# A change to a kernel

A Trainium2 kernel in Tile. Each change is traced through the code before it is run; then its result is given, and at the end why.

## The inputs

From the reference program:

~~~python
D_MODEL = 1024
BATCH = 1
SEQ = 512
DEPTH = 1
GRID_W = 64
CTX_LEN = 256
MIX_WIDTH = D_MODEL
RWKV_WIDTH = MIX_WIDTH // 2
HEAD_SIZE = 64
RWKV_HEADS = RWKV_WIDTH // HEAD_SIZE
FNET_WIDTH = MIX_WIDTH - RWKV_WIDTH
FNET_GROUPS = 8
FNET_GROUP_W = FNET_WIDTH // FNET_GROUPS
DECAY_LORA = 64
ICLR_LORA = 64
GATE_LORA = 128
N_DIR = 2
SHIFT_WIDTH = 3 * RWKV_WIDTH + N_DIR * (DECAY_LORA + ICLR_LORA + GATE_LORA)
IN_WIDTH = SHIFT_WIDTH + FNET_WIDTH
N_EXPERTS = 32
TOP_K = 4
D_FF = D_MODEL
SWIGLU_LIMIT = 7.0
SWIGLU_ALPHA = 1.702
EXPERT_BLOCK = 128
DEEPNORM_ALPHA = (2.0 * DEPTH) ** 0.25
DEEPNORM_BETA = (8.0 * DEPTH) ** -0.25
LN_EPS = 1e-5
GN_EPS = 64e-5
kernel_name = "hybrid_rwkv7_fnet_moe_prefix_dit_layer"
~~~

The reference program's inputs, by name, type and shape:

~~~text
x: float32 [1, 512, 1024]
c: float32 [1, 1024]
ctx: float32 [1, 256, 1024]
c_ctx: float32 [1024]
ln0_g: float32 [1024]
ln0_b: float32 [1024]
w_ada: float32 [1, 1024, 6144]
b_ada: float32 [1, 6144]
w_in: float32 [1, 1024, 2560]
mu_shift: float32 [1, 2048]
w0: float32 [1, 2, 512]
w2_decay: float32 [1, 2, 64, 512]
a0: float32 [1, 2, 512]
a2_iclr: float32 [1, 2, 64, 512]
g2_gate: float32 [1, 2, 128, 512]
r_k: float32 [1, 2, 8, 64]
k_k: float32 [1, 512]
k_a: float32 [1, 512]
gn_g: float32 [1, 512]
gn_b: float32 [1, 512]
w_fno: float32 [1, 8, 64, 64]
b_fno: float32 [1, 8, 64]
w_out: float32 [1, 1024, 1024]
ln1_g: float32 [1, 1024]
ln1_b: float32 [1, 1024]
w_router: float32 [1, 1024, 32]
b_router: float32 [1, 32]
w1: float32 [1, 32, 1024, 2048]
b1: float32 [1, 32, 2048]
w2: float32 [1, 32, 1024, 1024]
b2: float32 [1, 32, 1024]
ln2_g: float32 [1, 1024]
ln2_b: float32 [1, 1024]
~~~

## The kernel

This version passes the check below. Parts that the changes do not touch are left out, as marked.

~~~python
import math
from contextlib import ExitStack
import numpy as np
import concourse.bass as bass
import concourse.tile as tile
from concourse import mybir
from concourse._compat import with_exitstack
F32 = mybir.dt.float32
F32R = mybir.dt.float32r
BF16 = mybir.dt.bfloat16
I32 = mybir.dt.int32
U32 = mybir.dt.uint32
AF = mybir.ActivationFunctionType
ALU = mybir.AluOpType
PSUM = bass.MemoryType.PSUM
DRAM = bass.MemoryType.DRAM
T, TC, D = 512, 256, 1024
TA = T + TC
C = 64
NU = TA // C
# ... lines 21 to 23 left out
RW = TC + 2 * T
ALPHA = 2.0 ** 0.25
# ... lines 26 to 29 left out
    at, n = {}, 0
    for name, w in widths:
        at[name] = (n, n + w)
# ... lines 33 to 48 left out
RW = TC + 2 * T
def field(t, i0, n, nm, at=0):
    lat = i0 >= NCU
    (a, w), st = FLD[lat][nm], STEPW[lat]
    o = (i0 - at) * st if lat == (at >= NCU) else NCU * STEPW[0] + (i0 - NCU) * st
    return t[:, o:o + n * st].rearrange("p (i x) -> p i x", x=st)[:, :, a:a + w]
def shape_constants():
# ... lines 56 to 70 left out
    sc = 1.0 / math.sqrt(T)
    for h in range(2):
        tt = (p + 128 * h)[:, None].astype(np.int64)
        fe = (2 * np.arange(129))[None, :]
        fo = (2 * np.arange(128) + 1)[None, :]
        for nm, f in (("e", fe), ("o", fo)):
            a = 2 * np.pi * ((tt * f) % T) / T
            put(fct, FCT, f"c{nm}{h}", np.cos(a) * sc)
            put(fct, FCT, f"s{nm}{h}", np.sin(a) * sc)
    return cst, fct.astype(np.float32)
def columns(i):
    def col(a):
        return np.ascontiguousarray(np.asarray(a).reshape(-1, 128).T)
# ... lines 84 to 87 left out
def row_bcast(ap, n, off=0, parts=128):
    return bass.AP(tensor=ap.tensor, offset=ap.offset + off, ap=[[0, parts], [1, n]])
WAIT = "wait"
def stream(gen, cost):
    return [gen, float(cost), 0.0]
def weave(*streams, until=()):
    live = list(streams)
    while live:
        for s in sorted(live, key=lambda z: z[2] / z[1]):
            try:
                got = next(s[0])
            except StopIteration:
                live.remove(s)
                if until and not any(z is s_ for z in until for s_ in live):
                    return
                break
            if got != WAIT:
                s[2] += got or 1.0
                break
        else:
            raise RuntimeError("every stream waits")
@with_exitstack
def body(ctx, tc, I, out, dbg=None, stop=None):
    nc = tc.nc
    V, A, G, PE, SY = nc.vector, nc.scalar, nc.gpsimd, nc.tensor, nc.sync
    dbg = dbg or {}
    def pool(stack, name, bufs=1, **kw):
        return stack.enter_context(tc.tile_pool(name=name, bufs=bufs, **kw))
    dram = pool(ctx, "dram", space=DRAM)
    pre = ExitStack()
    keep = pool(pre, "keep", side="left")
    pp = pool(pre, "pp", side="left")
    sps, sad = ExitStack(), ExitStack()
    pskv, psp = (pool(sps, n, bufs=b, space=PSUM, side="left") for n, b in (("pskv", 2), ("psp", 1)))
    psa = pool(sad, "psa", bufs=1, space=PSUM, side="left")
    def bank(p):
        return p.tile([128, 512], F32, name="w")
# ... lines 125 to 136 left out
    x0d, h2d, accd = dt("x0d", (T, D)), dt("h2d", (T + 128, D)), dt("accd", (T + 128, D))
    rkvd, fd = dt("rkvd", (6, 128, TA)), dt("fd", (4, 128, T))
    mixd, modd, bond = dt("mixd", (512, T)), dt("modd", (8, 512)), dt("bond", (8, 128, T))
# ... lines 140 to 146 left out
    sgd = [pp.tile([128, T], F32, name=f"sgd{d}") for d in range(2)]
    sil0 = pp.tile([128, 8], F32, name="sil0")
    slo = ExitStack()
    lora = pool(slo, "lora", side="left")
# ... lines 151 to 155 left out
    pa = pool(sa, "pa", side="right")
    psx = pool(sa, "psx", bufs=4, space=PSUM, side="right")
# ... lines 158 to 162 left out
    with ExitStack() as s0:
        px = pool(s0, "px", side="left")
# ... lines 165 to 167 left out
        for j in range(6):
            x = px.tile([128, D], F32, name=f"x{j}")
# ... lines 170 to 172 left out
        A.activation(sg, cols[:, 0:16], AF.Tanh, scale=0.5)
        V.tensor_scalar(sg, sg, 0.5, 0.5, op0=ALU.mult, op1=ALU.add)
# ... lines 175 to 177 left out
        pm = [pj() for _ in range(4)]
        rs = px.tile([128, 6], F32, name="rs6")
        hT = px.tile([128, 8, TA], F32, name="hT")
        for k in range(KD):
# ... lines 182 to 184 left out
            for c0 in (0, 1024):
                wa = px.tile([128, 1024], F32, name="wa", bufs=WAB)
                SY.dma_start(wa, I["w_ada"][0, k * 128:(k + 1) * 128, c0:c0 + 1024])
                for m in range(2):
                    PE.matmul(pm[c0 // 512 + m][0:2], sil[:, k], wa[:, m * 512:(m + 1) * 512], start=(k == 0), stop=(k == KD - 1))
            if k < 6:
# ... lines 191 to 193 left out
                A.activation(rs[:, k:k + 1], mv[:, k, 1:2], AF.Sqrt, bias=epsl, scale=1.0)
                V.reciprocal(rs[:, k:k + 1], rs[:, k:k + 1])
                V.tensor_scalar(xs[k], xs[k], mv[:, k, 0:1], rs[:, k:k + 1], op0=ALU.subtract, op1=ALU.mult)
                o = (k * 128 + TC) % TA
                for h in range(2):
                    pt = bank(pskv)
# ... lines 200 to 203 left out
        for m in range(4):
            row2 = px.tile([2, 512], F32, name="row2", bufs=2)
            if m % 2:
                A.activation(row2, pm[m][0:2, :], AF.Copy)
            else:
                V.tensor_copy(row2, pm[m][0:2, :])
# ... lines 210 to 216 left out
        GB = px.tile([128, 2, 8, 2], F32, name="GB")
        for z, nm in ((0, "g0"), (1, "b0")):
            V.tensor_tensor(GB[:, z], mod[:, 1], cols_of(nm).unsqueeze(2).to_broadcast([128, 8, 2]), op=ALU.mult)
        V.tensor_tensor(GB[:, 1], GB[:, 1], mod[:, 0], op=ALU.add)
        for k in range(KD):
            hf = px.tile([128, TA], F32, name="hf", bufs=3)
            for q, c in enumerate((slice(TC, TA), slice(0, TC))):
                A.activation(hf[:, c], hT[:, k, c], AF.Identity, bias=GB[:, 1, k, q:q + 1], scale=GB[:, 0, k, q:q + 1])
            V.tensor_copy(hhi[:, k], hf)
            V.tensor_tensor(hlo[:, k], hf, hhi[:, k].bitcast(F32), op=ALU.subtract)
# ... lines 227 to 232 stand in the diff
            SY.dma_start(x0d[j * 128:(j + 1) * 128, :], xs[j])
    spb = ExitStack()
    pb = pool(spb, "pb", side="left")
    pad = pool(sad, "pad", side="left")
    Wc = pp.tile([128, 8, NU], F32, name="Wc")
    mc = pp.tile([128, 16, 3], F32, name="mc")
    V.tensor_scalar(mc[:, :, 0], cols_of("mu"), -1.0, 1.0, op0=ALU.mult, op1=ALU.add)
    V.tensor_scalar(mc[:, :, 1], cols_of("mu"), 0.25, None, op0=ALU.mult)
    V.tensor_scalar(mc[:, :, 2], cols_of("mu"), 0.5, None, op0=ALU.mult)
    hw, ha, hk = (pp.tile([128, 8], F32, name=n) for n in ("hw", "ha", "hk"))
# ... lines 243 to 246 left out
    pw = pool(sa, "pw", bufs=2, side="right")
# ... lines 248 to 254 left out
    def project(e, ctx_too, out):
        parts = ((TC, T), (0, TC))[:2 if ctx_too else 1]
        for _, n in parts:
            out.append(pj()[:, :n])
        for k0 in range(0, KD, KW):
            wr = pw.tile([128, KW, 128], F32, name="wr", bufs=RB)
            A.dma_start(wr, I["w_in"][0, k0 * 128:(k0 + KW) * 128, e * 128:(e + 1) * 128].rearrange("(k p) m -> p k m", p=128))
            wh = pw.tile([128, KW, 128], F32R, name="wh", bufs=HB)
            wl = pw.tile([128, KW, 128], F32R, name="wl", bufs=HB)
            A.activation(wh, wr, AF.Copy)
            V.tensor_tensor(wl, wr, wh.bitcast(F32), op=ALU.subtract)
# ... lines 266 to 272 left out
    KW, RB, HB = 4, 3, 3
    def mixed(e, ctx_too, dst):
        ps = []
        yield from project(e, ctx_too, ps)
# ... lines 277 to 281 left out
        A.activation(pl[:, 1:9, 1:65], ps[0].rearrange("p (r c) -> p r c", c=64), AF.Copy)
        A.activation(q[:, TC:], ps[0], AF.Copy, scale=mc[:, e, 0:1])
# ... lines 284 to 287 left out
        V.tensor_tensor(n2, n2, n1, op=ALU.add)
        V.scalar_tensor_tensor(dst[:, off:off + T], n2.rearrange("p a b -> p (a b)"), mc[:, e, 1:2], q[:, TC:],
                               op0=ALU.mult, op1=ALU.add)
        if ctx_too:
            pc_ = padc[i]
            A.activation(pc_[:, 1:257], ps[1], AF.Copy)
            A.activation(q[:, 0:TC], ps[1], AF.Copy, scale=mc[:, e, 0:1])
# ... lines 295 to 297 left out
    done = set()
    Rs = [dict(ct=ct) for ct in range(4)]
    def project_rkv(ct):
        for z, (e, both, nm) in enumerate(((4 + ct, True, "k"), (8 + ct, True, "v"), (ct, False, "r"))):
            n = TA if both else T
            if ct < 2:
                Rs[ct][nm] = pb.tile([128, n], F32, name=nm, bufs=2)
                yield from mixed(e, both, Rs[ct][nm])
# ... lines 306 to 310 left out
        done.add(ct)
    def project_gates():
        for d in range(2):
            yield from mixed(14 + d, False, sgd[d])
            A.activation(sgd[d], sgd[d], AF.Tanh, scale=0.5)
            V.tensor_scalar(sgd[d], sgd[d], 0.5, 0.5, op0=ALU.mult, op1=ALU.add)
            yield 1
    def project_f(ct):
# ... lines 319 to 321 left out
        f = pw.tile([128, T], F32, name="f", bufs=1)
        fr = pw.tile([128, TA], F32, name="q", bufs=1)[:, :T]
        A.activation(fr, p, AF.Copy)
        V.tensor_tensor(f[:, 0:256], fr[:, 0:256], fr[:, 256:512], op=ALU.add)
        V.tensor_tensor(f[:, 256:512], fr[:, 0:256], fr[:, 256:512], op=ALU.subtract)
        SY.dma_start(fd[ct], f)
        yield 1
    WB, AP_ = 4, ()
    def ada_rows():
        for nb in range(8):
            acc = pad.tile([128, 512], F32, name="acc", bufs=2)
            for k in range(KD):
                wr = pad.tile([128, 512], F32, name="war", bufs=WB)
                SY.dma_start(wr, I["w_ada"][0, k * 128:(k + 1) * 128, 2048 + nb * 512:2560 + nb * 512])
                if k == 0:
                    A.activation(acc, wr, AF.Copy, scale=sil0[:, 0:1])
                else:
                    if nb not in AP_:
                        V.scalar_tensor_tensor(acc, wr, sil0[:, k:k + 1], acc, op0=ALU.mult, op1=ALU.add)
                    else:
                        A.activation(wr, wr, AF.Copy, scale=sil0[:, k:k + 1])
                        G.tensor_tensor(acc, acc, wr, op=ALU.add)
                yield 0.125
            p = bank(psa)[0:1]
# ... lines 346 to 349 left out
            SY.dma_start(modd[nb:nb + 1, :], br)
# ... lines 351 to 356 left out
    def narrow(pool_, ps, sq, ntile, prep):
        pn = bank(ps)
# ... lines 359 to 362 left out
        rb = pool_.tile([128, 2 * ntile, 64], F32, name="rb", tag="rb")
        V.tensor_copy(rb, rn.unsqueeze(2).to_broadcast([128, 2 * ntile, 64]))
        res = []
        for a in range(0, ntile, 4):
            n = min(4, ntile - a)
            p = bank(ps)[:, :n * 128]
            for j in range(n):
                PE.transpose(p[:, j * 128:(j + 1) * 128],
                             rb[:, 2 * (a + j):2 * (a + j) + 2, :].rearrange("p a b -> p (a b)"), ident)
# ... lines 372 to 375 left out
    def prepare_kv(R):
        ct = R["ct"]
        while ct not in done:
            yield WAIT
        if ct > 1:
            for z, (nm, n) in enumerate((("k", TA), ("v", TA), ("r", T))):
                R[nm] = pb.tile([128, n], F32, name=nm, bufs=2)
                SY.dma_start(R[nm], rkvd[3 * (ct - 2) + z, :, :n])
        k, v = R["k"], R["v"]
        kkr = tmp("kkr")
        A.activation(kkr, k, AF.Copy, scale=col("kk", ct))
# ... lines 387 to 393 left out
        kkh = R["kkh"] = pb.tile([128, TA], F32, name="kkh", bufs=2)
# ... lines 395 to 399 left out
        for (o, n) in ((TC, T), (0, TC)):
            p = bank(pskv)[:, :n]
# ... lines 402 to 405 left out
        for d in range(2):
            for m0, n in ((0, 2), (2, 4)):
                p = bank(pskv)
# ... lines 409 to 418 left out
        done.add(("kv", ct))
    def prepare(R):
        ct = R["ct"]
        rows = slice(ct * 128, (ct + 1) * 128)
        wr = pb.tile([128, 4, 128], F32, name="lwr", tag="rb")
        wh, wl = (pb.tile([128, 4, 128], F32R, name=n) for n in ("lwh", "lwl"))
        for h in HALF:
            SY.dma_start(wr[h, 0:2], I["w2_decay"][0, :, :, rows].rearrange("d r c -> r d c"))
            SY.dma_start(wr[h, 2:4], I["a2_iclr"][0, :, :, rows].rearrange("d r c -> r d c"))
        A.activation(wh, wr, AF.Copy)
        for d, h in enumerate(HALF):
            V.tensor_tensor(wl[h, d::2], wr[h, d::2], wh[h, d::2].bitcast(F32), op=ALU.subtract)
        sg, cs, th, E, Ei, Lt = ({} for _ in range(6))
        def lora_tanh(z, d, bias, name):
            t = pb.tile([128, TA], F32, name=f"{name}{d}")
            z += d
            for (o, n) in ((TC, T), (0, TC)):
                p = bank(psp)[:, :n]
                PE.matmul(p, wh[:, z], xs4[z][:, o:o + n], start=True, stop=False)
                PE.matmul(p, wl[HALF[d], z], xs4[z][HALF[d], o:o + n], start=False, stop=True)
                A.activation(t[:, o:o + n], p, AF.Tanh, bias=bias, scale=0.5)
# ... lines 440 to 452 left out
        while ("kv", ct) not in done:
            yield WAIT
        r, k, v, kkh = R["r"], R["k"], R["v"], R["kkh"]
# ... lines 456 to 458 left out
        for d in range(2):
            Lt[d] = pb.tile([128, NU // 2, 4, 64], F32, name=f"Lt{d}")
            V.scalar_tensor_tensor(Lt[d][:, :, 1:3, :], pairs(d, th[d]), 1.0, pairs(d, kkh), op0=ALU.add, op1=ALU.mult)
            A.activation(th[d], th[d], AF.Identity, bias=hk[:, 4 + ct:5 + ct], scale=hk[:, ct:ct + 1])
            G.tensor_tensor(th[d], k, th[d], op=ALU.mult)
            E[d], Ei[d] = sg[d], cs[d]
            A.activation(E[d], cs[d], AF.Exp, scale=-DEC)
            A.activation(Ei[d], cs[d], AF.Exp, scale=DEC)
            yield 1
        for d in range(2):
# ... lines 469 to 472 left out
            kkf, Ef = fl(chunks(kkh)), fl(chunks(E[d]))
# ... lines 474 to 485 left out
            for i0, n, o, w in ((0, NCU, 0, 64), (NCU, NU - NCU, TC, 128)):
                SY.dma_start(field(chd[ct], i0, n, f"R{d}"), Rt[:, o:o + n * w].rearrange("p (i c) -> p i c", c=w))
            yield 1
        for d in range(2):
            bk = cs[d][:, 0:T]
            V.scalar_tensor_tensor(bk, r, col("rk", 4 * d + ct), th[d][:, TC:], op0=ALU.mult, op1=ALU.mult)
            p = bank(psp)
# ... lines 493 to 496 left out
        done.add(("prep", ct))
    def products(R):
        ct, E = R["ct"], envs[R["ct"] // 2]
        pc = E.pq
        while ("prep", ct) not in done:
            yield WAIT
        Ma = R["Ma"] = E.pM.tile([128, 4, NU, 64], F32, name="Ma", bufs=2)
# ... lines 504 to 506 left out
        if E.Rbs is None:
            E.Rbs = [pc.tile([128, 4, 2, 128], F32, name=f"Rb{z}") for z in range(E.rb)]
            for t_ in E.Rbs:
                G.memset(t_[HALF[0], :, 1], 0.0)
                G.memset(t_[HALF[1], :, 0], 0.0)
# ... lines 512 to 518 left out
        def turn(s0, d, fl, Lh):
            pt = bank(E.pspr)
# ... lines 521 to 524 left out
            for nm in (f"Mh{d}", f"Mr{d}"):
                if nm in fl:
                    A.dma_start(field(chd[ct], s0, 4, nm), fl[nm])
        def av(s0, fl):
            ps = bank(E.pspr).rearrange("p (i h c) -> p i h c", i=4, h=2)
            for i in range(4):
                for d, u in enumerate(step_chunks(s0 + i)):
                    e = u % 2
                    for p in range(2):
                        PE.matmul(ps[HALF[1 - e], i, p, :], Ma[HALF[e], 2 * p + d, u, :],
                                  Vt[HALF[e], s0 + i, 64 * p:64 * p + 64], start=True, stop=True)
            A.activation(fl["AV"], ps.rearrange("p i h c -> p i (h c)"), AF.Copy)
            A.dma_start(field(chd[ct], s0, 4, "AV"), fl["AV"])
        later = []
        for s0 in range(0, NU, 4):
# ... lines 540 to 543 left out
            for d in range(2):
                for nm in (f"Mr{d}", f"Mh{d}")[not lat:]:
                    fl[nm] = pc.tile([128, 4, 128], F32, name="pk", bufs=E.pk)
                Lu, u0 = Lts[d], u0s[d]
                order = (lambda z: z) if d == 0 else (lambda z: z[:, ::-1])
                Rb = E.Rbs[nR % len(E.Rbs)][:, :, :, 0:w]
                nR += 1
                for p in range(2):
                    SY.dma_start(Rb[HALF[p], :, p], field(chd[ct], s0, 4, f"R{d}")[HALF[p]])
                Lh = pc.tile([128, 4, 128], F32, name="Lh", bufs=E.lh)
# ... lines 554 to 556 left out
                else:
                    for z in range(4):
                        i = s0 + (z if d == 0 else 3 - z)
                        A.activation(Lh[:, z], Lu[:, u0 + z, :], AF.Copy, scale=Wc[:, 2 * ct + d, i:i + 1])
                nz = 256 // w
                for z0 in range(0, 4, nz):
                    ps = E.psb.tile([128, 512], F32, name="big").rearrange("p (z h c) -> p z h c", z=nz, h=2)
                    for z in range(nz):
                        PE.matmul(ps[:, z], Lu[:, u0 + (z0 + z if d == 0 else 3 - z0 - z), :],
                                  Rb[:, z0 + z], start=True, stop=True)
                    ua = u0 + (z0 if d == 0 else 4 - nz - z0)
                    V.tensor_tensor(order(Ma[:, d::2, ua:ua + nz, :].rearrange("p h u c -> p u h c")), ps[:, :, :, 0:64],
                                    msk[0].unsqueeze(1).to_broadcast([128, nz, 2, 64]), op=ALU.mult)
                    if lat:
                        V.tensor_tensor(fl[f"Mr{d}"][:, z0:z0 + nz].rearrange("p z (h c) -> p z h c", h=2), ps[:, :, :, 64:128],
                                        msk[1].unsqueeze(1).to_broadcast([128, nz, 2, 64]), op=ALU.mult)
                    yield nz / 2
                while later:
# ... lines 575 to 577 left out
                yield 1
            fl["AV"] = pc.tile([128, 4, 128], F32, name="pk", bufs=E.pk)
            later.append((av, s0, fl))
        for f, *a in later:
            f(*a)
            yield 1
        done.add(("prod", ct))
    def step_chunks(i):
        return i, (NCU - 1 - i if i < NCU else NU - 1 - (i - NCU))
    def solve(R):
        ct, E = R["ct"], envs[R["ct"] // 2]
# ... lines 589 to 595 stand in the diff
        for q in range(4):
            e = 1 - q // 2
            src = Ma[Q[q], 0:1, e:e + 1, 32 * (q % 2):32 * (q % 2) + 32]
            A.activation(Xc[Q[q]].rearrange("p (a b) t -> p a b t", a=2),
                         bass.AP(tensor=src.tensor, offset=src.offset, ap=[src.ap[0], [8 * 128, 2], [128, 16], [1, 32]]),
                         AF.Copy)
        G.memset(Tm, 0.0)
        G.memset(Tm.rearrange("p t s -> p (t s)")[:, ::33], 1.0)
        V.transpose(X.rearrange("p t s -> p t s"), Xc.rearrange("p u t -> p t u"))
        for s in range(31):
            n, m = 31 - s, s + 1
            tm = pS.tile([128, 256], F32, name="tm", tag=f"tm{z2}")[:, :n * m].rearrange("p (n m) -> p n m", m=m)
            W.tensor_tensor(tm, X[:, s + 1:, s:s + 1].to_broadcast([128, n, m]),
                            Tm[:, s:s + 1, 0:m].to_broadcast([128, n, m]), op=ALU.mult)
            W.tensor_tensor(Tm[:, s + 1:, 0:m], Tm[:, s + 1:, 0:m], tm, op=ALU.add)
# ... lines 611 to 622 stand in the diff
                for hf in range(2):
                    qa, qb, e = Q[2 * hf], Q[2 * hf + 1], 1 - hf
                    for z in range(n):
                        pd, m = divmod(u0 + z, 6)
                        o = slice(z * 32, (z + 1) * 32)
                        if src == 0:
                            PE.matmul(ps[qb, o], Ma[qa, pd, 2 * m + e, 32:64], T1[qa, ix(u0 + z), :], start=True, stop=True)
                        else:
                            PE.matmul(ps[qa, o], Hs[qb, u0 + z, :], TT[qb, ix(u0 + z), 32:64], start=True, stop=True)
                for hf in range(2):
                    qa, qb = Q[2 * hf], Q[2 * hf + 1]
                    if src == 0:
                        A.activation(Hs[qb, u0:u0 + n, :], ps[qb, :n * 32].rearrange("p (u c) -> p u c", c=32), AF.Copy)
                    else:
                        V.tensor_copy(TT[qa, ix(u0):ix(u0) + n, 32:64], ps[qa, :n * 32].rearrange("p (u c) -> p u c", c=32))
                yield 1
        done.add(("solve", ct))
    def chain(g, TT, Ys, Sb, pc, psc):
        S = None
        for i in range(NU):
# ... lines 643 to 649 left out
            def f(nm, win=win, lay=lay):
                return win[:, :, lay[nm][0]:lay[nm][0] + lay[nm][1]]
# ... lines 652 to 654 left out
            if S is not None:
# ... lines 656 to 661 left out
                for d in range(2):
                    for z in range(2):
                        PE.matmul(px[uh[d], z], f(f"R{d}")[:, z, 0:64], S[:, z, d].rearrange("p h c -> p (h c)"),
# ... lines 665 to 671 left out
            for d in range(2):
                for z in range(2):
                    for p in range(2):
                        n = (2 * p + d) * 6 + us[d] // 2
                        PE.matmul(pu[uh[d], z, p], TT[z][uh[d], ix(n), :], X1[uh[d], z, 64 * p:64 * p + 64],
# ... lines 677 to 681 left out
            if i < NU - 1:
                pS = psc.tile([128, 2, 2, 128], F32, name="pS", tag=f"ch{g}")
                for d in range(2):
                    for z in range(2):
                        PE.matmul(pS[:, z, d], f(f"Mh{d}")[:, z], UV[:, z, d], start=True, stop=True)
                Sn = Sb[i % len(Sb)]
                for p in range(2):
                    ps_ = pS[HALF[p], :, :, 64 * p:64 * p + 64]
# ... lines 690 to 693 left out
            if i >= NCU:
                py = psc.tile([128, 2, 2, 64], F32, name="py", tag=f"py{g}")
                for d in range(2):
                    for z in range(2):
                        PE.matmul(py[:, d, z], S[:, z, d].rearrange("p h c -> p (h c)"), f(f"R{d}")[:, z, 64:128],
# ... lines 699 to 707 left out
            done.add(("step", g, i))
            yield 1
    def finish(g, blocks):
        cts = (2 * g, 2 * g + 1)
        four = [(z, d) for z in range(2) for d in range(2)]
        for j, step in blocks:
            while ("step", g, step) not in done or g and ("mix", 0) not in done:
                yield WAIT
            if g not in gate:
                g2 = pf.tile([128, 2, 2, 128], F32, name="g2")
                bon = pf.tile([128, 2, 2, T], F32, name="bon")
# ... lines 719 to 721 left out
                gate[g] = g2, bon
                gate[g] += tuple(pm[g].tile([128, 2, T], F32R, name=f"{n}g{g}") for n in ("mxh", "mxl"))
                for z, k in enumerate(cts):
                    mxh[k], mxl[k] = gate[g][2][:, z], gate[g][3][:, z]
            g2, bon, mh, ml = gate[g]
# ... lines 727 to 730 left out
            pn = bank(psw)
# ... lines 732 to 734 left out
            A.activation(rn, pn[:, 0:8], AF.Sqrt, bias=epsg, scale=1.0 / 64)
            V.reciprocal(rn, rn)
            rb = pf.tile([128, 8, 64], F32, name="rb", bufs=2)
            V.tensor_copy(rb, rn.unsqueeze(2).to_broadcast([128, 8, 64]))
            p = bank(psw)
            for q in range(4):
                PE.transpose(p[:, q * 128:(q + 1) * 128], rb[:, 2 * q:2 * q + 2].rearrange("p a b -> p (a b)"), ident)
# ... lines 742 to 745 left out
            p = bank(psw)
            for q, (z, d) in enumerate(four):
                PE.matmul(p[:, q * 128:(q + 1) * 128], g2[:, z, d], sgd[d][:, tk], start=True, stop=True)
            p = p.rearrange("p (z d t) -> p z d t", z=2, d=2)
            for z, ct in enumerate(cts):
                V.scalar_tensor_tensor(y[:, z], y[:, z], col("gb", ct), p[:, z], op0=ALU.add, op1=ALU.mult)
            m = y[:, :, 0]
            V.tensor_tensor(m, m, y[:, :, 1], op=ALU.add)
            if "mix" in dbg:
                for z, ct in enumerate(cts):
                    SY.dma_start(dbg["mix"][ct * 128:(ct + 1) * 128, tk], m[:, z])
            A.activation(mh[:, :, tk], m, AF.Copy)
# ... lines 758 to 768 stand in the diff
        return wh, wl
    def out_mm(p, j, k, w, first, last):
# ... lines 771 to 805 stand in the diff
        for n in range(2):
            p = pso.tile([128, 512], F32, name="pm")
            PE.matmul(p, ident, base[:, j, n * 512:(n + 1) * 512], start=True, stop=False)
            for k in (2, 3):
                out_mm(p, j, k, w2_[k, n], False, k == 3)
# ... lines 811 to 820 stand in the diff
        wf = pfn.tile([128, 4, 64], F32, name="wf")
        SY.dma_start(wf, I["w_fno"][0].rearrange("(c g) p e -> (g p) c e", g=2))
        for ct in range(4):
            f = pfn.tile([128, T], F32, name="f", bufs=2)
            SY.dma_start(f, fd[ct])
            f = f.rearrange("p (s t) -> p s t", s=2)
            bd = pfn.tile([128, 2, 128], F32, name="bd")
            G.memset(bd, 0.0)
            p = bank(psf)
            for q, nm in enumerate(("cc", "cs")):
                PE.matmul(p[:, 64 * q:64 * q + 64], Fc[nm], wf[:, ct, :], start=True, stop=True)
# ... lines 832 to 834 left out
            Gs = pfn.tile([128, 2, 2, 256], F32, name="Gs")
            for sd in range(2):
                p = bank(psf).rearrange("p (h c) -> p h c", h=2)
# ... lines 838 to 842 left out
            yf = pfn.tile([128, T], F32, name="yf")
            y2 = yf.rearrange("p (m two) -> p m two", two=2)
            for sd, nm, n in ((0, "e", 129), (1, "o", 128)):
                ab = bank(psf)
                pa_, pb_ = ab[:, 0:129], ab[:, 129:258]
                for h in range(2):
                    PE.matmul(pa_[:, :n], Gs[:, sd, h, 0:128], Fc[f"c{nm}{h}"], start=(h == 0), stop=(h == 1))
                for h in range(2):
                    PE.matmul(pb_[:, :n], Gs[:, sd, h, 128:256], Fc[f"s{nm}{h}"], start=(h == 0), stop=(h == 1))
                ca = pfn.tile([128, 129], F32, name="ca")
                A.activation(ca[:, :n], pa_[:, :n], AF.Identity, bias=col("bf", ct), scale=1.0)
                if sd == 0:
                    V.tensor_tensor(y2[:, 0:129, 0], ca[:, :129], pb_[:, :129], op=ALU.subtract)
                    V.tensor_tensor(y2[:, 129:256, 0], ca[:, 127:0:-1], pb_[:, 127:0:-1], op=ALU.add)
                else:
                    V.tensor_tensor(y2[:, 0:128, 1], ca[:, :128], pb_[:, :128], op=ALU.subtract)
# ... lines 859 to 864 stand in the diff
                try:
                    got = next(gen)
                except StopIteration:
                    return
            yield got
    def seq(*gens):
        for g in gens:
            yield from g
    for z in range(2):
        x = pb.tile([128, TA], F32, name=f"sg{z}")
# ... lines 875 to 878 left out
        for d in range(2):
            A.activation(xs4[2 * z + d][HALF[d]], x[HALF[d]], AF.Copy)
            V.tensor_tensor(xs4[2 * z + d][HALF[1 - d]], x[HALF[d]], xs4[2 * z + d][HALF[d]].bitcast(F32), op=ALU.subtract)
    UK, UP, ADA = 3000, 3000, 8
    def ready(pair):
        return [stream(urgent(seq(*[f(R) for R in Rs[2 * pair:2 * pair + 2]]), by), c)
                for f, by, c in ((prepare_kv, UK, 10), (prepare, UP, 24))]
    first, ada = ready(0), stream(urgent(ada_rows(), 300), 8)
    inp = stream(seq(*[project_rkv(c) for c in range(4)], project_gates(), *[project_f(c) for c in range(4)]), 18)
    weave(inp, *first, ada)
    sa.close()
    sad.close()
    class Pair:
        Rbs = None
    sT, sM, sQ, sR, sW, sC, sF, sO, sY, sf = ([ExitStack(), ExitStack()] for _ in range(10))
    envs, TTs = [Pair(), Pair()], []
    def open_pair(g, side, pr, psn, **kw):
        E = envs[g]
        pT = pool(sT[g], f"pT{g}", side=side)
        for z in range(2):
            TTs.append(pT.tile([128, 32, 64], F32, name=f"TT{2 * g + z}"))
# ... lines 900 to 910 stand in the diff
        return [stream(urgent(seq(*[products(R) for R in two]), UQ), 2 * 19 * 2)] + [
            stream(urgent(solve(R), US), 22) for R in two]
    def start_chain(g, side):
        pc_ = pool(sC[g], f"pch{g}", side=side)
        psc = pool(sC[g], f"psc{g}", space=PSUM, side=("left", "right")[g])
# ... lines 916 to 930 stand in the diff
    sR[0].close()
# ... lines 932 to 955 stand in the diff
    ck = pool(sK, "ck", side="right")
    P = Pair()
    P.po = po
    post = moe(tc, I, ck, h2d, accd, modd, P)
    next(post)
# ... lines 961 to 969 stand in the diff
    weave(cb, of, *fin)
    sC[1].close()
    sO[1].close()
    next(post)
    weave(stream(finish(1, half[2:]), 4))
    if "mix" in dbg:
        SY.dma_start(dbg["mix"][512:1024, :], mixd)
    def free():
        sF[0].close()
        sO[0].close()
        sY[0].close()
        sT[1].close()
        pre.close()
    P.out, P.mixer, P.free, P.order, P.dbg, P.stop = out, out_last, free, JS, dbg, stop
# ... lines 984 to 987 left out
    sK.close()
# ... lines 989 to 1031 left out
def moe(tc, I, ck, h2d, accd, modd, P):
    nc = tc.nc
    V, A, G, PE, SY = nc.vector, nc.scalar, nc.gpsimd, nc.tensor, nc.sync
    ctx = ExitStack()
    def pool(stack, name, bufs=1, **kw):
        return stack.enter_context(tc.tile_pool(name=name, bufs=bufs, **kw))
    dram = pool(ctx, "pdram", space=DRAM)
    ovtd = dram.tile([NBLK, 4], F32, name="ovtd")
    mc, tri = ck.tile([128, NMC - 128], F32, name="mcst"), P.po.tile([128, 128], F32, name="tri")
# ... lines 1041 to 1057 left out
    wrt = P.po.tile([128, KD, NE], F32, name="wrt")
    SY.dma_start(wrt, I["w_router"][0].rearrange("(k p) e -> p k e", p=128))
    brt = P.po.tile([128, NE], F32, name="brt")
    SY.dma_start(brt, row_bcast(I["b_router"], NE))
    gbc, mcol = P.po.tile([128, 16], F32, name="gbc"), P.po.tile([128, 16], F32, name="mcol")
    SY.dma_start(gbc, I["cols"][:, COL["g1"][0]:COL["b1"][1]])
    SY.dma_start(mcol.rearrange("p (z k) -> p z k", k=8),
                 bass.AP(tensor=modd.tensor, offset=modd.offset + 1024, ap=[[1, 128], [1024, 2], [128, 8]]))
# ... lines 1066 to 1078 left out
    def slots(cap, r, rhs):
        res = []
        for o, n in blocks(cap):
# ... lines 1082 to 1090 left out
            V.tensor_scalar(s6[:, 2:3], p[:, 2:3], 1.0, None, op0=ALU.subtract)
# ... lines 1092 to 1095 left out
            V.tensor_tensor(idx, s6[:, 0:1], s6[:, 2:3], op=ALU.subtract)
# ... lines 1097 to 1099 left out
        for _, gt, O, p, s6, w in res:
            for j in range(4):
                PE.matmul(p[:, 3:6], O[:, j, 0:w], rhs[:, j, 3:6], start=(j == 0), stop=(j == 3))
            V.tensor_reduce(gt, p[:, 3:6], mybir.AxisListType.X, ALU.add)
            V.tensor_scalar(gt, gt, 0.5, None, op0=ALU.mult)
    def halves(n, view, p, hi, lo):
        A.activation(view(hi, slice(0, n)), p, AF.Copy)
        V.tensor_tensor(view(lo, slice(width(n) - n, width(n))), p, view(hi, slice(0, n)).bitcast(F32), op=ALU.subtract)
    class Expert:
        def __init__(self, cap, r, rhs, selcol):
# ... lines 1110 to 1112 left out
            self.X, self.sel, self.AT, self.act, self.final = [], [], [], {}, False
# ... lines 1114 to 1116 left out
        def fetch(self):
# ... lines 1118 to 1126 left out
            for (idx, _), (_, n) in zip(self.sl, self.bl):
                x = B.tile([128, D], F32, "xg", 3)
                G.indirect_dma_start(out=x[0:n], out_offset=None, in_=h2d[:, :],
# ... lines 1130 to 1133 left out
        def split(self):
            for x, (_, n) in zip(self.xs, self.bl):
# ... lines 1136 to 1142 left out
                self.X.append((xh, xl))
        def product(self, view, c0, X, bias, after):
# ... lines 1145 to 1154 left out
            def split(s):
# ... lines 1156 to 1159 left out
                A.activation(hi, raw, AF.Copy, scale=B.go if c < HELD else 1.0)
                (G if c % LOG == LOG - 1 else V).tensor_tensor(lo, raw, hi.bitcast(F32), op=ALU.subtract)
                box[s] = hi, lo
            def multiply(s):
# ... lines 1164 to 1171 left out
                for n, b, ks, o, f, l in todo:
                    xh, xl = X[b]
# ... lines 1174 to 1297 left out
        def tile(self, shape, dt, name, bufs):
            return self.p[name in LATE].tile(shape, dt, name=name, bufs=min(bufs, self.most))
# ... lines 1300 to 1313 left out
        G.indirect_dma_start(out=accd[:, :], out_offset=bass.IndirectOffsetOnAxis(ap=toki[:, j:j + 1], axis=0),
                             in_=y, in_offset=None, compute_op=ALU.add)
# ... lines 1316 to 1344 left out
    po = pool(so, "pl", side="left")
# ... lines 1346 to 1354 left out
    B = Buffers(None, praw, None, RAWB, SPLITB, 9)
# ... lines 1356 to 1359 left out
    cb = pool(sb_, "cb", side="right")
# ... lines 1361 to 1414 left out
        x = po.tile([128, D], F32, name="xo", bufs=2)
        G.tensor_tensor(x, y, ag, op=ALU.mult)
        G.tensor_tensor(x, x, ab, op=ALU.add)
# ... lines 1418 to 1432 left out
    pr = pool(sr, "pr", side="left")
    psr = pool(sr, "psr", bufs=2, space=PSUM, side="right")
    ps1 = pool(sr, "ps1", bufs=1, space=PSUM, side="right")
    def small(n, dt=F32, parts=128):
        t_ = pr.tile([parts] + (list(n) if isinstance(n, tuple) else [n]), dt, name="sm", tag=f"sm{small.n}")
# ... lines 1438 to 1448 left out
    V.tensor_tensor(inc, inc, bc(need), op=ALU.is_le)
    V.tensor_tensor(eqm, eqm, inc, op=ALU.mult)
    V.tensor_tensor(gtm, gtm, eqm, op=ALU.add)
# ... lines 1452 to 1454 left out
    V.tensor_tensor(ex, ex, gtm, op=ALU.mult)
# ... lines 1456 to 1459 left out
    V.tensor_tensor(gw, ex, bc(ssum), op=ALU.mult)
# ... lines 1461 to 1482 left out
    V.tensor_scalar(krow, krow, kcol, None, op0=ALU.is_gt)
# ... lines 1484 to 1512 left out
    V.scalar_tensor_tensor(rm, ppos, 1.0, sels, op0=ALU.add, op1=ALU.mult)
# ... lines 1514 to 1531 left out
    V.tensor_tensor(inb, exc, nb, op=ALU.add)
# ... lines 1533 to 1535 left out
    V.tensor_tensor(oh, oh, oh2, op=ALU.mult)
# ... lines 1537 to 1559 left out
        V.tensor_scalar(B.go, first.sl[0][0], 0.0, 1.0, op0=ALU.mult, op1=ALU.add)
    experts.rest()
    two = B.weights([128, 2, 1024], F32, "raw")
# ... lines 1563 to 1567 left out
    sf = ExitStack()
    pf = pool(sf, "pf", bufs=4, side="left")
    with ExitStack() as sv:
        pv = pool(sv, "pv", side="left")
        B = Buffers((pv, pv), pv, pv, 2, 3, 1)
# ... lines 1573 to 1621 left out
        A.activation(f, f, AF.Identity, bias=rs[:, 1:2], scale=rs[:, 0:1])
        for E, c in parts:
# ... lines 1624 to 1640 left out
    I = {k: nc.dram_tensor("in_" + k, a.shape, mybir.dt.from_np(a.dtype), kind="ExternalInput").ap()
         for k, a in arrays.items()}
# ... lines 1643 to 1647 left out
~~~

## The check

Each version is built for the chip and then run in the instruction-level simulator with its race detector on. The run must end, and the outputs must be finite and agree with the reference within bounds. A version can fail by a data race, a semaphore race, a deadlock, NaN or inf, wrong values, a read of memory that it has not written, or a refusal by the build. The simulator fills memory that was never written with NaN and refuses most reads of bytes that still belong to an earlier tile. Tile gives a tile its slot at its first write; tiles of one tag take their slots in the order in which the code first writes them, while other ready work may be reordered; a deadlock over slots is found when the kernel is built.

## Change 1, to the kernel above

~~~diff
--- before.py
+++ after.py
@@ -227,6 +227,8 @@
         gb0 = [px.tile([128, D], F32, name="gb0", tag="wa", bufs=WAB) for _ in range(2)]
         SY.dma_start(gb0[0], row_bcast(I["ln0_g"], D))
         SY.dma_start(gb0[1], row_bcast(I["ln0_b"], D))
+        for z in range(2):
+            A.activation(gb0[z], gb0[z], AF.Copy, scale=ALPHA)
         for j in range(4):
             G.tensor_tensor(xs[j], xs[j], gb0[0], op=ALU.mult)
             G.tensor_tensor(xs[j], xs[j], gb0[1], op=ALU.add)
@@ -589,7 +591,8 @@
         pS = E.pX
         while ("prod", ct) not in done:
             yield WAIT
-        Ma, TT, z2 = R["Ma"], TTs[ct], ct % 2
+        Ma, TT, z2 = R["Ma"], TTs[ct], ct % 2 if E.two else 0
+        tA, tB = (f"Xc{z2}", f"X{z2}") if E.two else ("T1", "Hs")
         W = (V, G)[ct in POOLED]
         Xc = pS.tile([128, 32, 32], F32, name="Xc", tag=f"Xc{z2}")
         X, Tm = (pS.tile([128, 32, 32], F32, name=n, tag=f"{n}{z2}") for n in ("X", "Tm"))
@@ -611,12 +614,12 @@
             if s % 2:
                 yield 1
         V.transpose(TT[:, :, 32:64].rearrange("p u t -> p t u"), Tm)
-        T1 = pS.tile([128, 32, 32], F32, name="T1", tag=f"Xc{z2}")
+        T1 = pS.tile([128, 32, 32], F32, name="T1", tag=tA)
         V.transpose(T1.rearrange("p u s -> p s u"), Tm.rearrange("p t s -> p s t"))
         for hf in range(2):
             A.activation(TT[Q[2 * hf], :, 0:32], TT[Q[2 * hf], :, 32:64], AF.Copy)
         yield 1
-        Hs = pS.tile([128, 24, 32], F32, name="Hs", tag=f"X{z2}")
+        Hs = pS.tile([128, 24, 32], F32, name="Hs", tag=tB)
         for src in range(2):
             for (u0, n) in ((0, 16), (16, 8)):
                 ps = bank(psso[ct % 2])
@@ -758,11 +761,10 @@
             V.tensor_tensor(ml[:, :, tk], m, mh[:, :, tk].bitcast(F32), op=ALU.subtract)
             yield 1
         done.add(("mix", g))
-    def split_w(p, k, n, bufs, scale=False):
-        wr = pq.tile([128, 512], F32, name="wor", bufs=2)
+    def split_w(p, pr, k, n, bufs):
+        wr = pr.tile([128, 512], F32, name="wor", bufs=2)
         SY.dma_start(wr, I["w_out"][0, k * 128:(k + 1) * 128, n * 512:(n + 1) * 512])
-        if scale:
-            G.tensor_tensor(wr, wr, gt1[:, n * 512:(n + 1) * 512], op=ALU.mult)
+        G.tensor_tensor(wr, wr, gate["gt1"][:, n * 512:(n + 1) * 512], op=ALU.mult)
         wh, wl = (p.tile([128, 512], F32R, name=nm, bufs=bufs) for nm in ("woh", "wol"))
         A.activation(wh, wr, AF.Copy)
         G.tensor_tensor(wl, wr, wh.bitcast(F32), op=ALU.subtract)
@@ -771,35 +773,59 @@
         tk = slice(j * 128, (j + 1) * 128)
         for i, (a, b) in enumerate(((mxh[k], w[0]), (mxl[k], w[0]), (mxh[k], w[1]))):
             PE.matmul(p, a[:, tk], b, start=first and i == 0, stop=last and i == 2)
+    def load_gt1(p):
+        gate["gt1"] = p.tile([128, D], F32, name="gt1")
+        SY.dma_start(gate["gt1"], row_bcast(modd, D))
+    def out_fnet(pe, ps):
+        load_gt1(pe)
+        ks = (4, 5, 6, 7)
+        for n in range(2):
+            w = {}
+            for k in ks:
+                w[k] = split_w(pe, pe, k, n, 5)
+                yield 0.5
+                if n == 0:
+                    if k == 4:
+                        while "fnet" not in done:
+                            yield WAIT
+                    f = pe.tile([128, T], F32, name="xo", bufs=2)
+                    SY.dma_start(f, mixd[(k - 4) * 128:(k - 3) * 128, :])
+                    mxh[k], mxl[k] = (pe.tile([128, T], F32R, name=f"{nm}{k}") for nm in ("mxh", "mxl"))
+                    A.activation(mxh[k], f, AF.Copy)
+                    V.tensor_tensor(mxl[k], f, mxh[k].bitcast(F32), op=ALU.subtract)
+            for j in JS:
+                z = x0d[j * 128:(j + 1) * 128, n * 512:(n + 1) * 512]
+                x = pe.tile([128, T], F32, name="xo", bufs=2)
+                SY.dma_start(x, z)
+                p = bank(ps)
+                for k in ks:
+                    out_mm(p, j, k, w[k], k == 4, k == 7)
+                V.tensor_tensor(x, x, p, op=ALU.add)
+                SY.dma_start(z, x)
+                yield 1
+        done.add("out")
     def out_first():
-        SY.dma_start(gt1, row_bcast(modd, D))
-        for k in range(4, 8):
-            f = pq.tile([128, T], F32, name="xo", bufs=2)
-            SY.dma_start(f, mixd[(k - 4) * 128:(k - 3) * 128, :])
-            mxh[k], mxl[k] = (pq.tile([128, T], F32R, name=f"{n}{k}") for n in ("mxh", "mxl"))
-            A.activation(mxh[k], f, AF.Copy)
-            V.tensor_tensor(mxl[k], f, mxh[k].bitcast(F32), op=ALU.subtract)
-            yield 1
+        while "out" not in done:
+            yield WAIT
+        load_gt1(pq)
         for n in range(2):
             cn = slice(n * 512, (n + 1) * 512)
             w = {}
-            for k in (4, 5, 6, 7, 0, 1):
-                w[k] = split_w(pq, k, n, 7)
+            for k in (0, 1):
+                w[k] = split_w(pq, pq, k, n, 4)
                 yield 0.5
             while ("mix", 0) not in done:
                 yield WAIT
             for j in JS:
-                x = pq.tile([128, T], F32, name="xo", bufs=2)
+                x = pq.tile([128, T], F32, name="xo", bufs=4)
                 SY.dma_start(x, x0d[j * 128:(j + 1) * 128, cn])
                 p = pso.tile([128, 512], F32, name="pm")
-                for k in (4, 5, 6, 7, 0, 1):
-                    out_mm(p, j, k, w[k], k == 4, k == 1)
-                t_ = pq.tile([128, 512], F32, name="to")
-                V.tensor_tensor(t_, p, gt1[:, cn], op=ALU.mult)
-                V.scalar_tensor_tensor(base[:, j, cn], x, ALPHA, t_, op0=ALU.mult, op1=ALU.add)
+                for k in (0, 1):
+                    out_mm(p, j, k, w[k], k == 0, k == 1)
+                V.tensor_tensor(base[:, j, cn], x, p, op=ALU.add)
                 yield 1
             for k in (2, 3):
-                w2_[k, n] = split_w(po, k, n, 4, True)
+                w2_[k, n] = split_w(po, pq, k, n, 4)
                 yield 0.5
     def out_last(j):
         two = []
@@ -811,10 +837,6 @@
             two.append(p)
         return two
     def fnet():
-        z0 = pfn.tile([128, D], F32, name="z0")
-        G.memset(z0, 0.0)
-        for z in (h2d[T:T + 128, :], accd[T:T + 128, :]):
-            SY.dma_start(z, z0)
         fct = pfn.tile([128, NFCT], F32, name="fct")
         SY.dma_start(fct, I["fct"])
         Fc = {k: fct[:, a:b] for k, (a, b) in FCT.items()}
@@ -859,6 +881,7 @@
                     V.tensor_tensor(y2[:, 128:256, 1], ca[:, 127::-1], pb_[:, 127::-1], op=ALU.add)
                 yield 1
             SY.dma_start(mixd[ct * 128:(ct + 1) * 128, :], yf)
+        done.add("fnet")
     def urgent(gen, by):
         while True:
             with tc.high_priority(by):
@@ -900,11 +923,8 @@
             G.memset(TTs[-1][:, :, 0:32], 0.0)
         if g == 1:
             E.Ys = pool(sY[0], "pY", side=side).tile([128, 4, 2, T], F32, name="Ys")
-        if g == 1:
-            E.pq = pool(sQ[g], f"pq{g}", side=side)
         E.pM, E.pX = (pool(sM[g], f"{n}{g}", side=side) for n in ("pM", "pX"))
-        if g == 0:
-            E.pq = pool(sQ[g], f"pq{g}", side=side)
+        E.pq = pool(sQ[g], f"pq{g}", side=side)
         E.pspr, E.psb = (pool(sR[g], f"{n}{g}", bufs=b, space=PSUM, side="right") for n, b in (("pspr", pr), ("psb", psn)))
         E.__dict__.update(kw)
         two = Rs[2 * g:2 * g + 2]
@@ -916,15 +936,20 @@
         Sb = [pc_.tile([128, 2, 2, 2, 64], F32, name=f"S{g}{i}") for i in range(3)]
         for t_ in Sb:
             G.memset(t_, 0.0)
+        if g == 0:
+            for z in (h2d, accd):
+                for n in range(2):
+                    SY.dma_start(z[T:T + 128, n * 512:(n + 1) * 512], Sb[2].rearrange("p a b c d -> p (a b c d)"))
         return stream(urgent(chain(g, TTs[2 * g:2 * g + 2], Ys, Sb, pc_, psc), UC[g]), CA if g == 0 else 36)
     PR, FN = 1, 0
     JS = (1, 2, 0, 3)
     sK = ExitStack()
+    FC, FO = 16, 20
     LHP = (0, 1)
     POOLED = ()
     CA, UC, US, UQ = 18, (1, 1), 1, 60
     psso = [pool(sW[0], f"psso{z}", space=PSUM, side="right") for z in range(2)]
-    prod0, *sol0 = open_pair(0, "right", 1, 2, lh=2, pk=4, rb=2)
+    prod0, *sol0 = open_pair(0, "right", 1, 2, lh=2, pk=4, rb=2, two=False)
     second = ready(1)
     weave(*second, prod0, *sol0, until=(*second, prod0))
     sQ[0].close()
@@ -932,24 +957,28 @@
     spb.close()
     slo.close()
     sps.close()
-    prod1, *sol1 = open_pair(1, "left", 2, 4, lh=3, pk=6, rb=2)
+    prod1, *sol1 = open_pair(1, "left", 2, 2, lh=3, pk=4, rb=2, two=True)
     Ys = envs[1].Ys
-    weave(prod1, *sol0, *sol1, until=(prod1, *sol0))
+    psf = pool(sf[0], "psf", bufs=2, space=PSUM, side="left")
+    pfn = pool(sf[1], "pfn", side="right")
+    fn = stream(fnet(), FC)
+    mxh, mxl, w2_, gate, pm = {}, {}, {}, {}, {}
+    weave(prod1, *sol0, *sol1, fn, until=(prod1, *sol0, fn))
     sR[1].close()
+    sQ[1].close()
+    sf[1].close()
     sM[0].close()
-    psf = pool(sf[0], "psf", bufs=2, space=PSUM, side="left")
     ca = start_chain(0, "right")
-    pfn = pool(sf[1], "pfn", side="right")
-    fn = stream(fnet(), 16)
-    weave(*sol1, ca, fn, until=sol1)
+    pe = pool(sf[1], "pe", side="right")
+    fo = stream(out_fnet(pe, psf), FO)
+    weave(*sol1, ca, fo, until=(*sol1, fo))
+    sf[1].close()
     sM[1].close()
-    sQ[1].close()
     sW[0].close()
     po = pool(sO[0], "po", side="left")
     pf = pool(sF[0], "pf", side="left")
     cb = start_chain(1, "left")
-    weave(ca, cb, fn, until=(ca, fn))
-    sf[1].close()
+    weave(ca, cb, until=(ca,))
     sC[0].close()
     sf[0].close()
     sT[0].close()
@@ -961,9 +990,8 @@
     pq = pool(sO[1], "pq", side="right")
     pso = pool(sO[0], "pso", bufs=3, space=PSUM, side="left")
     psw = pool(sF[0], "psw2", bufs=2, space=PSUM, side="left")
-    gt1 = po.tile([128, D], F32, name="gt1")
     base = po.tile([128, 4, D], F32, name="base")
-    mxh, mxl, w2_, gate, pm = {}, {}, {}, {}, (pq, po)
+    pm = (pq, po)
     half = [(j, NCU + max(2 * j + 1, 7 - 2 * j)) for j in JS]
     of = stream(out_first(), 20)
     fin = [stream(finish(0, half), 8), stream(finish(1, half[:2]), 4)]
~~~

### Trace

1. Hunks in order.
- LN block: scales `gb0[0]`, `gb0[1]` in place by ALPHA, so `x0d` holds ALPHA times the normalised row.
- `solve`: for `two=False`, `z2` is 0 for both ct values, with T1 and Hs on tags "T1" and "Hs".
- `split_w`: the raw tile comes from `pr`, and the product with `gate["gt1"]` is unconditional.
- `out_fnet`: new; adds the products of k = 4..7 into `x0d`. `out_first` keeps k = 0, 1.
- `fnet`: loses `z0` and gains `done.add("fnet")`.
- `open_pair`: opens pq last for both pairs.
- `start_chain`: zeroes rows T..T+127 of `h2d` and `accd` from `Sb[2]`.
- The rest: weaves, psn 4 to 2, pk 6 to 4, close order, dictionaries moved.

2. Is the algebra kept? Before: `base` = x·ALPHA + (sum of mix·w)·gt1. After: x0d = ALPHA·x, w is multiplied by gt1 by column, and `out_fnet` adds k = 4..7 before `out_first` adds k = 0, 1. The weights for k = 2, 3 were already scaled. The sums agree. The scale in `A.activation(gb0[z], gb0[z], AF.Copy, scale=ALPHA)` is an immediate on SBUF fp32, which ScalarE takes.

3. Are the DRAM accesses ordered? `x` is loaded from `z`, added to `p`, and stored to the same `z`; the tile `x` links the three. `out_first` reads x0d by the same tracked DRAM tile, and `while "out" not in done` places its code after. The add has one PSUM and one SBUF input, which the Trainium skill's PSUM page allows on VectorE. The zero rows: `Sb[2]` is 2·2·2·64 = 512 fp32, matching a 512-column half; its memset precedes, and the chain's first write to it (i = 2) is a tracked write after read.

4. Pool order. Right SBUF: pT0, pM0, pX0, then pfn after pq0 closes; closes run sf[1], sM[0]. Left: pT1, pY, pM1, pX1, pq1; sQ[1] closes before sM[1]. Then pch0 and pe on the right, pe closed first. The stacks nest. PSUM in the third weave: psso 2 + pspr 2 + psb 2 + psf 2 = 8 banks, exactly the eight there are. The SBUF total cannot be formed, since keep and several tiles are left out.

5. New names. `gate["gt1"]` is loaded by `load_gt1(pe)` before the first `split_w`, and again from pq in `out_first`. `mxh`, `mxl`, `gate` exist before the generators first run; `pm` is rebound to (pq, po) before `finish` runs. `woh` has 5 slots for 4 live. These close.

6. Now `solve` for pair 0. `prod0, *sol0 = open_pair(0, "right", 1, 2, lh=2, pk=4, rb=2, two=False)` gives two solve streams, ct 0 and ct 1. Both take `z2` = 0, so both write tags Xc0, X0, Tm0 and `tag=f"tm{z2}"` = tm0. The pool is `E.pX = pool(sM[g], ...)` with bufs = 1, so each tag has one slot. Previously ct 1 had its own tags.

7. Can the two solves overlap in code order? Solve ct 1 may start once `("prod", 1)` is in `done`. Solve ct 0 starts after `("prod", 0)`. `weave` always takes the non-waiting stream with the least done/cost, so at the moment products ends, solve ct 0 stands at the ratio that prod0 reached, give or take one step.

8. Count solve: `if s % 2: yield 1` over s = 0..30 yields 15 times; one more after T1; four in the src loop; 20 in all over cost 22. The tm loop is complete only after 15/22 = 0.68.

9. Count products per ct: three s0 groups, two d each. Per d, `yield nz / 2` totals 2 (w = 64: one yield of 2; w = 128: two of 1), plus the `yield 1` after the flush: 3. Six of these give 18. The tail `for f, *a in later` yields once for each entry still held. The body of `while later:` lies in lines 575 to 577, left out, and lines 504 to 518 are partly left out too.

10. What do the printed lines alone give? 18 per ct plus the tail, with at least the `av` entry there: about 19 or 20, so 38 to 40 over cost `2 * 19 * 2` = 76, a ratio near 0.5. If the hidden flush yielded once per entry (about nine entries per ct), the total would be near 54 and the ratio 0.71. The three hidden lines must also append the delayed `turn`, as no printed line does so; that leaves little room for a yield inside the while. The ratio near 0.5 is the better supported.

11. Does anything hold prod0 back? Its wait on `("prep", ct)` is met, since the first weave ran `ready(0)` without `until`. So solve ct 0 cannot run far ahead.

12. Run it at 0.526 (40/76). Solve ct 0 has made 12 yields (12/22 = 0.545), with s = 0..23 emitted. Solve ct 1 stands at 0, so it is picked first and emits Xc, X, Tm and its tm tiles for s = 0 onward, before ct 0 emits s = 24..30. If the weave ends then by `until`, the next one carries the same ratios, and ct 1 is still ahead in turn.

13. Slots. Xc of ct 1 is free to go: ct 0's Xc was last read by its first transpose. X of ct 1 (`V.transpose(X..., Xc...)`) needs slot X0, held until ct 0's X reads at s = 24..29 and the last at s = 30 are done. Those reads write new tm tiles on tag tm0. Tiles of one tag are first written in code order, and ct 1's tm for s = 0 stands earlier. That tm reads `X[:, s + 1:, s:s + 1]` of ct 1, which waits for X0. Thus: X(1) waits for ct 0's s = 24, that waits for tm(1, 0), and that waits for X(1). Reordering of ready work does not help, since none of the three is ready. The cycle closes.

14. Would the new T1 and Hs tags avoid it? They serve the later case, in which ct 0 is past its s loop: ct 0's T1 and Hs are then written first and released without ct 1. They do not touch X0, Tm0 or tm0. Pair 1 has `two=True` and separate tags; no cycle there.

15. Weighing. Output sums, DRAM order, pool nesting and PSUM banks close. The one open fault is the shared single-slot tags X0 and tm0 under two interleaved solve streams. It depends on the products ratio being below 0.68, which the printed yields support but hidden lines could raise. The forecast is a slot deadlock found while the kernel is built, before any value is computed.

Verdict before the run: it deadlocks (chance of passing: 30 in 100).

### Result

The version deadlocked.

~~~text
DeadlockException: Deadlock detected!
Tile Tm_3003 (needed by I-3008, InstMemset from kernel.py::605) is waiting for a slot of tag 'Tm0' of pool 'pX0' (bufs=1); all of that tag's slots are held by Tm_2607.
Tile X_3002 (needed by I-3010, InstStreamTranspose from kernel.py::607) is waiting for a slot of tag 'X0' of pool 'pX0' (bufs=1); all of that tag's slots are held by X_2606.
If the tiles on a line above must be live at the same time, raise bufs= for their tag or give some of them another tag.
  line 1672, in kernel: with tile.TileContext(nc, schedule_with_timeline_sim=True) as tc:
~~~

## Trying a fix

Step 13 found this fault. `Tm_2607` and `X_2606`, of the solve first in code order, hold the one slot of tags `Tm0` and `X0` in `pX0`; `Tm_3003` and `X_3002` of the other solve wait. The change's `ct % 2 if E.two else 0` shares them; one solve must finish first.

~~~diff
--- before.py
+++ after.py
@@ -930,5 +930,6 @@
         two = Rs[2 * g:2 * g + 2]
         return [stream(urgent(seq(*[products(R) for R in two]), UQ), 2 * 19 * 2)] + [
-            stream(urgent(solve(R), US), 22) for R in two]
+            stream(urgent(seq(*[solve(R) for R in rs_]), US), 22 * len(rs_))
+            for rs_ in ((two[:1], two[1:]) if E.two else (two,))]
     def start_chain(g, side):
         pc_ = pool(sC[g], f"pch{g}", side=side)
~~~

Pair 0 becomes one stream of cost 44, so every use of ct 0's `X0`, `Tm0`, `tm0`, `T1` and `Hs` tiles precedes ct 1's first writes, and no wait points to later code. Pair 1 keeps its two streams and separate tags. `until` still covers the single stream through `*sol0`. Banks and pool sizes stay unchanged. The remaining risk is a space total, an ordering or a value fault in left-out lines that the deadlock hid. Chance of passing: 82 in 100.

The patched version passed the check.

The run confirms that one stream for pair 0 removes the slot deadlock and that no other fault stops the simulated version, which was not run on a chip. The patch cures the fault. It gives up the interleaving of pair 0's two solves in code order. "one solve must finish first" is too strong: separate tags, as `ct % 2` gave before, would also end the cycle, with more slots held. Even with shared tags, it is enough that the first solve reaches its last use of each shared tile without waiting on the second; it need not finish before the second starts.

## Why change 1 failed

The rule that decides the case stands with the check: tiles of one tag take their slots in the order in which the code first writes them, while other ready work may be reordered. Two solves may share single-slot tags only if the code of the first reaches its last use of each shared tile without needing a tile of the second that waits for that same shared tile.

In the earlier passing kernel `z2` was `ct % 2`, which gave each solve of a pair its own tags, so `weave` could mix their code freely. The scratch tag `tm0` is likely the link that closes the cycle; the message does not name what blocks the holders.

On a chip. The build stops while the instructions are being ordered, so no program exists and nothing reaches a chip.

The trace in hindsight. The forecast of the trace was right, and steps 6 and 13 decided it.

The recount holds: 15 yields in the `s` loop and 20 per solve; 18 per ct in `products` before the tail; 40/76 is 0.526, and 12 yields put solve ct 0 at s = 23.

Step 10 rested on left-out lines, including its guess that they append the delayed `turn`. The result settles that the two solves overlapped while shared tiles were held; the exact trip in step 12 is not shown.

Step 15 names `X0` and `tm0`; the message lists `X0` and `Tm0`, so the `tm0` link remains likely. The patched version passed, so what steps 2 to 5 found to close, and the SBUF total that step 4 left open, met no objection from the check.

To carry over. When a change makes two woven generators share single-slot tags, check whether the second can emit its first writes before the first generator has emitted its last use, and follow every shared tag, scratch tiles included, for a cycle of slot waits.
